# A change to a kernel

A Trainium2 kernel in Tile. Each change is traced through the code before it is run; then its result is given, and at the end why.

## The inputs

From the reference program:

~~~python
D_MODEL = 1024
BATCH = 1
SEQ = 2048
DEPTH = 2
N_A_LAYERS = DEPTH // 2
N_B_LAYERS = DEPTH - N_A_LAYERS
SSM_EXPAND = 2
D_INNER = SSM_EXPAND * D_MODEL
SSM_HEAD_DIM = 64
SSM_HEADS = D_INNER // SSM_HEAD_DIM
SSM_GROUPS = 4
SSM_STATE = 128
CONV_WIDTH = 4
CHUNK = 256
CONV_DIM = D_INNER + 2 * SSM_GROUPS * SSM_STATE
SSM_IN_DIM = D_INNER + CONV_DIM + SSM_HEADS
MLA_HEADS = 16
QK_NOPE = 64
QK_ROPE = 32
V_HEAD = 64
Q_LORA = 384
KV_LORA = 256
ROPE_BASE = 10000.0
Q_BLOCK = 128
MLA_IN_DIM = Q_LORA + MLA_HEADS * V_HEAD
EPS = 1e-6
kernel_name = "yoco_mamba2_mla_hybrid"
~~~

The reference program's inputs, by name, type and shape:

~~~text
x: float32 [1, 2048, 1024]
positions: int32 [1, 2048]
g_pre: float32 [2, 1024]
ssm_w_in: float32 [1, 1024, 5152]
ssm_conv_w: float32 [1, 4, 3072]
ssm_conv_b: float32 [1, 3072]
ssm_dt_bias: float32 [1, 32]
ssm_A_log: float32 [1, 32]
ssm_D: float32 [1, 32]
ssm_g_out: float32 [1, 2048]
ssm_w_out: float32 [1, 2048, 1024]
kv_g_in: float32 [1024]
kv_w_down: float32 [1024, 288]
kv_g_latent: float32 [256]
kv_w_up: float32 [256, 2048]
mla_w_in: float32 [1, 1024, 1408]
mla_g_q: float32 [1, 384]
mla_w_uq: float32 [1, 384, 1536]
mla_w_out: float32 [1, 1024, 1024]
g_final: float32 [1024]
~~~

## The kernel

This version passes the check below. Parts that the changes do not touch are left out, as marked.

~~~python
from contextlib import ExitStack, nullcontext
from itertools import zip_longest
import numpy as np
import concourse.bass as bass
import concourse.tile as tile
from concourse import mybir
from concourse._compat import with_exitstack
F32 = mybir.dt.float32
F32R = mybir.dt.float32r
BF16 = mybir.dt.bfloat16
F16 = mybir.dt.float16
I32 = mybir.dt.int32
AF = mybir.ActivationFunctionType
ALU = mybir.AluOpType
AX = mybir.AxisListType
PSUM = bass.MemoryType.PSUM
DRAM = bass.MemoryType.DRAM
P = 128
T = 2048
D = 1024
DI = 2048
G = 4
H = 32
NH = 16
EPS = 1e-6
TB = 512
NB = T // TB
KD = D // P
NEG = -1.0e30
WRAW = 5
WSP = 5
AHEAD = 10
UPS = (0, 1, 2, 3, 6, 4, 5)
SZ = 4
EV0 = ['big', 'Xp', 'big', 'Sp', 'wsp']
EV1 = ['big', 'yT', 'Xp', 'big', 'Sp']
HELD = 3
READY = 8
ROOM = 1700, 1300, 900
TURN = 3
MSCALE = 64.0
LIFT = 2.75
MAGIC = 12582912.0
XSCALE = 1024.0
CSCALE = 2048.0
TINY = 2.0 ** -100
TWO_PI = 6.283185307179586
PI_LO = 3.1415925
INV = [
# ... lines 50 to 54 left out
PACKED = (("ident", P), ("triu", P), ("mask", P), ("g0", KD), ("go", 16), ("cw", 96), ("cb", 24),
          ("g1", KD), ("gk", KD), ("gkl", 2), ("gqs", 3), ("inv", 1),
          ("dtb", H), ("ea", H), ("Dsk", H))
PACK = sum(n for _, n in PACKED)
C1, C2, C3 = 6.28125, 1.93500518798828125e-3, 3.01991598196e-7
class Net:
    def __init__(self, tc, a):
        self.tc, self.nc, self.a = tc, tc.nc, a
        self.n = 0
        self.late = ["y", "Xd", "st0", "st1", "y", "Xd", "st2", "st3"]
    def name(self, s):
        self.n += 1
        return f"{s}_{self.n}"
    def t(self, pool, tag, shape, dt=F32, bufs=None):
        return pool.tile(shape, dt, name=self.name(tag), tag=tag, bufs=bufs)
    def mm3(self, out, l_hi, l_lo, r_hi, r_lo, start, stop):
        mm = self.nc.tensor.matmul
        mm(out, l_hi, r_hi, start=start, stop=False)
        mm(out, l_hi, r_lo, start=False, stop=False)
        mm(out, l_lo, r_hi, start=False, stop=stop)
    def sweep(self, nk, banks, weights, product, evacuate):
# ... lines 76 to 79 left out
        for n, (k, i) in enumerate(order):
# ... lines 81 to 85 left out
            if n % ni == ni - 1:
                yield
    def split(self, hi, lo, src, scale=None):
        nc = self.nc
        if scale is None:
            nc.scalar.activation(hi, src, AF.Copy)
            nc.vector.tensor_tensor(lo, src, hi.bitcast(F32), ALU.subtract)
        else:
            nc.scalar.activation(hi, src, AF.Copy, scale=scale)
            nc.vector.scalar_tensor_tensor(lo, src, scale, hi.bitcast(F32), ALU.mult, ALU.subtract)
    def pair16(self, hi, lo, src, scale=1.0):
        self.nc.scalar.activation(hi, src, AF.Copy, scale=scale)
        self.nc.vector.scalar_tensor_tensor(lo, src, scale, hi, ALU.mult, ALU.subtract)
    def kept(self, d, k, made, last):
        if k not in made:
            with self.tc.high_priority(AHEAD):
                c = min(2, last - k)
                u = self.t(self.wp, "wsp", [P, c, 2, d.shape[3]], F16, bufs=WSP)
                self.nc.sync.dma_start(u, d[k:k + c].rearrange("k p s c -> p k s c"))
            for j in range(c):
                made[k + j] = u[:, j, 0], u[:, j, 1]
        return made[k]
    def kept_late(self, d):
        with self.tc.high_priority(AHEAD):
            tag = self.late[0]
            self.late = self.late[1:] + self.late[:1]
            u = self.t(self.sp, tag, [P, 2, TB], F16, bufs=1 if tag[:2] == "st" else 2)
            self.nc.sync.dma_start(u, d)
        return u[:, 0], u[:, 1]
    def powers(self, ss, n, up, down):
        v = self.nc.vector
        ps = self.t(self.pp, "tr", [P, TB], bufs=4)
# ... lines 118 to 128 left out
    def w_in(self, kind, g, k):
        w = self.a["ssm_w_in"][k * P:(k + 1) * P]
        if kind == 0:
            return w[:, DI + DI:DI + DI + 1024].rearrange("p (n q c) -> p n q c", n=2, q=G)[:, :, g, :]
        c0 = (2 - kind) * DI + g * 512
        return w[:, c0:c0 + 512]
# ... lines 135 to 138 left out
        def fetch(kind, i, per):
            x, n = place(kind), D // per
            for j in range(per):
                d = x[:, j * n:(j + 1) * n]
                nc.sync.dma_start(d.rearrange("p (n c) -> p n c", n=2) if kind == 0 else d,
                                  self.w_in(kind, g, per * i + j))
                if hold:
                    self.held[kind, g, per * i + j] = d
            return x
# ... lines 148 to 159 left out
        lo, hi = kinds[0], kinds[-1] + 1
# ... lines 161 to 167 left out
    def settle(self):
        for d, u in self.owed:
            self.nc.sync.dma_start(d, u)
        self.owed = []
# ... lines 172 to 213 left out
    def rows_rms(self, tiles, junk, width):
        nc = self.nc
        ms = self.t(self.sm, "ms", [P, 4])
        for i, (x, j) in enumerate(zip(tiles, junk)):
            nc.scalar.activation(j, x, AF.Square, scale=float(width) ** -0.5,
                                 accum_out=ms[:, i:i + 1])
        return self.rsqrt(self.sm, ms[:, :len(tiles)], len(tiles))
    def transposed(self, tiles, k, tag="tr"):
        ps = self.t(self.pp, tag, [P, TB], bufs=4)
        for i, x in enumerate(tiles):
            self.nc.tensor.transpose(ps[:, i * P:(i + 1) * P], x[:, k * P:(k + 1) * P], self.ident)
        return ps
    def constants(self, cp):
        nc, a = self.nc, self.a
        self.pack = cp.tile([P, PACK], F32, name="pack")
        self.idb = cp.tile([P, P], BF16, name="idb")
        self.mk = cp.tile([P, P], BF16, name="mk")
        at = 0
        for name, n in PACKED:
            setattr(self, name, self.pack[:, at:at + n])
            at += n
    def layer_constants(self, cp):
# ... lines 236 to 240 left out
        self.ones_r = cp.tile([P, P], F32R, name="ones")
        self.ones = self.ones_r.bitcast(F32)
        nc.vector.memset(self.ones, 1.0)
        self.halo = cp.tile([P, 24, 3], F32, name="halo")
        nc.vector.memset(self.halo, 0.0)
        self.halfpi = cp.tile([P, 1], F32, name="halfpi")
        nc.vector.memset(self.halfpi, TWO_PI / 4)
        self.wdt = cp.tile([P, KD, 2, H], F16, name="wdt")
        self.up, self.down = (cp.tile([P, G, 3], F32, name=n) for n in ("up", "down"))
        gu = self.t(self.sm, "hs", [P, 53], bufs=1)
        self.gu = gu[:, 0:6 * KD].rearrange("p (g n k) -> p g n k", g=2, n=3)
        self.half = cp.tile([P, G], F32, name="half")
        self.xdown = cp.tile([P, 1], F32, name="xdown")
        self.gou, self.wod = (cp.tile([P, n], F32, name=m) for m, n in (("gou", 16), ("wod", G)))
        self.ku = cp.tile([P, 1], F32, name="ku")
        self.gains = cp.tile([P, 2 * KD + 2 + 3 + 2], F32, name="gains")
# ... lines 257 to 260 left out
        self.mdown = cp.tile([P, 5], F32, name="mdown")
        self.kdown, self.qdown, self.ddown, self.gdown, self.ghalf = (self.mdown[:, i:i + 1] for i in range(5))
        self.dtdown = cp.tile([P, 1], F32, name="dtdown")
# ... lines 264 to 281 left out
    def layers(self):
        with ExitStack() as ctx:
            tc = self.tc
            early = ExitStack()
            self.hh = early.enter_context(tc.tile_pool(name="hh", bufs=8, side="right"))
            self.wp = ctx.enter_context(tc.tile_pool(name="wp", bufs=4))
            self.sp = ctx.enter_context(tc.tile_pool(name="sp", bufs=2))
            cp = ctx.enter_context(tc.tile_pool(name="fc", bufs=1))
            self.fd = ctx.enter_context(tc.tile_pool(name="fd", bufs=2, space=DRAM))
            self.mamba(cp)
            self.mla(early)
    def mamba(self, cp):
# ... lines 294 to 303 left out
        def later(kind):
            return self.t(self.hh, "hx", [P, D], bufs=4)
        def together(*parts):
            for group in zip_longest(*parts):
                yield
        def beneath(part, *others):
            for _ in part:
                for other in others:
                    next(other, None)
                yield
        def behind(part, n):
            for _ in range(n):
                yield
            yield from part
# ... lines 318 to 324 left out
        def thinned(part, n):
            for m, _ in enumerate(part):
                yield
                if m % n == n - 1:
                    yield
        background = thinned(self.second_weights(), 2)
        for n, (b, g) in enumerate(items):
# ... lines 332 to 341 left out
            if n + 1 < len(items):
# ... lines 343 to 349 left out
                parts += [beneath(self.xbc(*items[n + 1]), beside, fresh),
                          beneath(self.zgate(*items[n + 1]), beside, turned)]
                if b < 2 or (b, g) == (NB - 1, G - 2):
                    parts.append(beside)
                total += 24
# ... lines 355 to 357 left out
            if g == G - 2:
                parts.append(turned)
                total += 2
                if b + 1 < NB:
                    parts.append(self.steps(b + 1))
                    total += 1
            scan, done, step = self.ssd(b, g), 0, 0
            for part in parts:
                for _ in part:
                    step += 1
                    while done * total < 20 * step and done < 20:
                        next(scan, None)
                        done += 1
            for _ in scan:
                pass
        self.tail = self.outp(*items[-1])
    def second_weights(self):
# ... lines 375 to 377 left out
        def make(todo):
            raws = []
            for m, (src, gain, d) in enumerate(todo):
# ... lines 381 to 384 left out
                if owed:
                    self.nc.sync.dma_start(*owed.pop())
                n = src.shape[1]
                u = self.t(self.wp, "wraw", [P, 2, n], F16, bufs=WRAW)
                self.pair16(u[:, 0], u[:, 1], raws[m][:, :n], gain)
                owed.append((d, u))
                yield
        def rows(w, k, c0, n):
            return w[k * P:(k + 1) * P, c0:c0 + n]
        w_in = a["mla_w_in"]
        todo = [(rows(w_in, k, 384, TB), self.g1u[:, k:k + 1], self.wg_d[0][k]) for k in range(KD)]
        todo += [(rows(a["kv_w_down"], k, 0, 288), self.gku[:, k:k + 1], self.wd_d[k]) for k in range(KD)]
        todo += [(rows(w_in, k, 0, 384), self.g1u[:, k:k + 1], self.wq_d[k]) for k in range(KD)]
        todo += [(rows(a["kv_w_up"], k, n * TB, TB), self.gklu[:, k:k + 1], self.wu_d[n][k])
                 for n in range(2) for k in range(2)]
        yield from make(todo)
        yield from self.value_weights(owed)
        todo = [(rows(a["mla_w_uq"], k, n * TB, TB), self.gqu[:, k:k + 1], self.wu_d[4 + n][k])
                for n in (2, 0, 1) for k in range(3)]
        todo += [(rows(w_in, k, 384 + TB, TB), self.g1u[:, k:k + 1], self.wg_d[1][k]) for k in range(KD)]
        yield from make(todo)
        self.nc.sync.dma_start(*owed.pop())
        yield
    def value_weights(self, owed):
        nc, v = self.nc, self.nc.vector
        for n in range(2):
            cs = slice(1024 + n * 512, 1536 + n * 512)
            raw = [self.t(self.wp, "wraw", [P, TB], bufs=WRAW) for _ in range(2)]
            for k in range(2):
                nc.sync.dma_start(raw[k], self.a["kv_w_up"][k * P:(k + 1) * P, cs])
            if owed:
                nc.sync.dma_start(*owed.pop())
            yield
            u = [self.t(self.wp, "wraw", [P, TB], F32R, bufs=WRAW) for _ in range(2)]
            for k in range(2):
                nc.scalar.activation(u[k], raw[k], AF.Abs, scale=self.gkl[:, k:k + 1])
            yield
            ps = self.t(self.pp, "tr", [P, TB], bufs=4)
            for k in range(2):
                nc.tensor.matmul(ps, self.ones_r, u[k], start=k == 0, stop=k == 1)
            x = self.t(self.sp, "cacc", [P, TB], bufs=2)
            v.tensor_scalar(x, ps, TINY, None, ALU.max)
            e = self.t(self.sp, "craw", [P, TB], I32, bufs=3)
            v.tensor_scalar(e, x.bitcast(I32), 23, None, ALU.logical_shift_right)
            f = self.t(self.sp, "cacc", [P, TB], I32, bufs=2)
            v.tensor_scalar(f, e, -1, 264, ALU.mult, ALU.add)
            v.tensor_scalar(f, f, 23, None, ALU.logical_shift_left)
            v.tensor_scalar(e[0:1], e[0:1], -25, None, ALU.add)
            v.tensor_scalar(e[0:1], e[0:1], 23, None, ALU.logical_shift_left)
            v.tensor_scalar(e[0:1].bitcast(F32), e[0:1].bitcast(F32), self.gdown[0:1], None, ALU.mult)
            nc.sync.dma_start(self.us_d[n * 512:(n + 1) * 512], e[0:1, :].bitcast(F32))
            for k in range(2):
                nc.gpsimd.tensor_tensor(raw[k], raw[k], f.bitcast(F32), ALU.mult)
            yield
            for k in range(2):
                w = self.t(self.wp, "wraw", [P, 2, TB], F16, bufs=WRAW)
                self.pair16(w[:, 0], w[:, 1], raw[k], self.gklv[:, k:k + 1])
                owed.append((self.wu_d[2 + n][k], w))
                yield
                nc.sync.dma_start(*owed.pop())
    def second_powers(self):
        nc, v, a = self.nc, self.nc.vector, self.a
        ss, first = self.t(self.sm, "hs", [P, 53], bufs=1), (0, 4, 13, 21, 45)
        def rows(w, k, c0, n):
            return w[k * P:(k + 1) * P, c0:c0 + n]
        pieces = [(rows(a["kv_w_up"], k, c * TB, TB), self.gkl[:, k:k + 1], ((0, 0, TB),))
                  for k in range(2) for c in range(2)]
        pieces += [(rows(a["mla_w_uq"], k, c * TB, TB), self.gqs[:, k:k + 1], ((1, 0, TB),))
                   for k in range(3) for c in range(3)]
        pieces += [(rows(a["kv_w_down"], k, 0, 288), self.gk[:, k:k + 1], ((2, 0, 256), (4, 256, 288)))
                   for k in range(KD)]
        pieces += [(rows(a["mla_w_in"], k, c0, n), self.g1[:, k:k + 1], ((3, 0, n),))
                   for k in range(KD) for c0, n in ((0, 384), (384, TB), (896, TB))]
        at, raws = list(first), []
        for m, (src, gain, sums) in enumerate(pieces):
            while len(raws) < min(m + 3, len(pieces)):
                raws.append(self.t(self.wp, "wraw", [P, TB], bufs=WRAW))
                ahead = pieces[len(raws) - 1][0]
                nc.sync.dma_start(raws[-1][:, :ahead.shape[1]], ahead)
            for i, lo, hi in sums:
                nc.scalar.activation(self.t(self.sp, "yt", [P, D], BF16, bufs=2)[:, lo:hi], raws[m][:, lo:hi],
                                     AF.Square, scale=gain, accum_out=ss[:, at[i]:at[i] + 1])
                at[i] += 1
# ... lines 468 to 479 left out
        ps = self.t(self.pp, "tr", [P, TB], bufs=4)
        nc.tensor.matmul(ps[:, 0:2], self.ones, x, start=True, stop=True)
        e = self.t(self.sm, "he", [P, 3], I32, bufs=1)
        v.tensor_copy(x, ps[:, 0:2])
        v.tensor_scalar(e[:, 0:2], x.bitcast(I32), 23, None, ALU.logical_shift_right)
        v.tensor_tensor(e[:, 2:3], e[:, 1:2], e[:, 0:1], ALU.subtract)
        v.tensor_scalar(e[:, 2:3], e[:, 2:3], 508, None, ALU.add)
        v.tensor_scalar(e[:, 2:3], e[:, 2:3], 2, None, ALU.logical_shift_right)
# ... lines 488 to 500 left out
    def load_x(self, b, src):
# ... lines 502 to 506 left out
        for c in range(4):
            for i, x in enumerate(xs):
                v = x[:, c * D // 4:(c + 1) * D // 4]
                if i == 3:
                    nc.scalar.activation(v, v, AF.Copy, scale=r[:, i:i + 1])
                else:
                    nc.vector.tensor_scalar(v, v, r[:, i:i + 1], None, ALU.mult)
    def prep(self, b):
        xs = self.xn.pop(b)
        self.xT[b] = []
        for k in range(KD):
            ps = self.transposed(xs, k)
            u = self.t(self.xq, "xT", [P, 2, TB], F16, bufs=8)
            self.pair16(u[:, 0, :], u[:, 1, :], ps, XSCALE)
            self.xT[b].append(u)
            if k % 4 == 3:
                yield
# ... lines 524 to 539 left out
    def fill(self, b):
        self.xT[b] = []
        for k in range(KD):
            u = self.t(self.xq, "xT", [P, 2, TB], F16, bufs=8)
            self.nc.sync.dma_start_transpose(u, self.xp_d[b][:, k * 2 * P:(k + 1) * 2 * P])
            self.xT[b].append(u)
            yield
    def xbc(self, b, g):
        nc, xT = self.nc, self.xT[b]
        outs = []
        for kind, chans, tag, bufs in ((0, [16 + g, 20 + g], "BC", 4), (1, [4 * g + j for j in range(4)], "xs", 8)):
            banks, made = [self.t(self.pp, "mm", [P, TB], bufs=4) for _ in chans], {}
            def weights(k):
                return self.wpair(b, kind, g, k, made)
            def product(bank, k, i, w, start, stop):
                s = slice(i * P, (i + 1) * P)
                self.mm3(bank, w[0][:, s], w[1][:, s], xT[k][:, 0, :], xT[k][:, 1, :], start, stop)
            def evacuate(bank, i):
                ch = chans[i]
                raw = self.t(self.sp, "craw", [P, TB + 3], bufs=3)
# ... lines 560 to 573 left out
    def zgate(self, b, g):
        nc, xT = self.nc, self.xT[b]
        banks, out, made = [self.t(self.pp, "mm", [P, TB], bufs=4) for _ in range(4)], [], {}
        def weights(k):
            return self.wpair(b, 2, g, k, made)
        def product(bank, k, i, w, start, stop):
            s = slice(i * P, (i + 1) * P)
            self.mm3(bank, xT[k][:, 0, s], xT[k][:, 1, s], *w, start, stop)
        def evacuate(bank, i):
            sz = self.t(self.sp, "sz", [P, TB], bufs=SZ)
            nc.scalar.activation(sz, bank, AF.Tanh, scale=self.half[:, g:g + 1])
            nc.vector.scalar_tensor_tensor(sz, sz, 1.0, bank, ALU.add, ALU.mult)
            out.append(sz)
        yield from self.sweep(KD, banks, weights, product, evacuate)
        self.sz[b, g] = out
    def rows_out(self, g, n, j):
        r0 = g * 512 + j * P
        return self.a["ssm_w_out"][r0:r0 + P, n * TB:(n + 1) * TB]
# ... lines 592 to 634 left out
    def outp(self, b, g):
# ... lines 636 to 641 left out
        for n in range(2):
            banks = [self.t(self.pp, "mm", [P, TB], bufs=4) for _ in range(4)]
            made = {}
            def weights(j):
                return self.w_out(b, g, n, j, made)
            def product(bank, j, i, w, start, stop):
                self.mm3(bank, yT[i][:, 0, j, :], yT[i][:, 1, j, :], *w, start, stop)
            def evacuate(bank, i):
                hv = hs[i][:, n * 512:(n + 1) * 512]
                nc.vector.scalar_tensor_tensor(hv, bank, rr[:, i:i + 1], hv, ALU.mult, ALU.add)
# ... lines 652 to 655 left out
    def steps(self, b):
        nc, v, xT = self.nc, self.nc.vector, self.xT[b]
        ps = self.t(self.pp, "tr", [P, TB], bufs=4)
# ... lines 659 to 665 left out
        ps = self.t(self.pp, "tr", [P, TB], bufs=4)
# ... lines 667 to 671 left out
        def tmp(tag):
            return self.t(self.sp, tag, [P, P])
        def b4(x):
            return x.unsqueeze(1).to_broadcast([P, 4, H])
        def v4(x):
            return x.rearrange("p (c h) -> p c h", c=4)
# ... lines 678 to 693 left out
        ps = self.t(self.pp, "tr", [P, TB], bufs=4)
# ... lines 695 to 705 left out
        d = self.fd.tile([P, P], F32, name=self.name("cumT"), tag="cumT")
# ... lines 707 to 709 left out
    def ssd(self, b, g):
# ... lines 711 to 716 left out
        def v8(x):
            return x.rearrange("p (h d) -> p h d", h=8)
        def pair(tag, n, bufs):
            return self.t(self.sp, tag, [P, 2, n], F32R, bufs=bufs)
        def halves(u, x):
            act(u[:, 0], x, AF.Copy)
            nc.gpsimd.tensor_tensor(u[:, 1], x, u[:, 0].bitcast(F32), ALU.subtract)
            return u
        def turn(y):
            ps = self.t(self.pp, "tr", [P, TB], bufs=4)
            for j in range(4):
                nc.tensor.transpose(ps[:, j * P:(j + 1) * P], y[:, j * P:(j + 1) * P], self.ident)
            u = self.t(self.sp, "yT", [P, 2, 4, P], F16 if b else F32R, bufs=4)
            (self.pair16 if b else self.split)(u[:, 0], u[:, 1], ps.rearrange("p (j t) -> p j t", j=4))
            self.yT[b, g].append(u)
# ... lines 732 to 734 left out
        for c in range(4):
            s = slice(c * P, (c + 1) * P)
            h0 = c * H + g * 8
            def heads(x):
                return x[:, h0:h0 + 8].unsqueeze(2).to_broadcast([P, 8, 64])
            first = b == 0 and c == 0
            last = b == NB - 1 and c == 3
            def between():
                pi = self.t(self.pp, "tr", [P, TB], bufs=4)
                self.mm3(pi, Ct[:, 0], Ct[:, 1], old[:, 0], old[:, 1], True, True)
                t = self.t(self.sp, "yt", [P, TB], bufs=2)
                v.tensor_tensor(v8(t), v8(pi), heads(ecum), ALU.mult)
                return t
            E = self.t(self.sp, "big", [P, D], bufs=2).rearrange("p (h t) -> p h t", h=8)
# ... lines 749 to 757 left out
            CB = self.t(self.sp, "CB", [P, P], bufs=2)
# ... lines 759 to 833 left out
    def ev(self, dt=F32R):
        self.evs = self.evs[1:] + self.evs[:1]
        tag = self.evs[0]
        if tag == "wsp":
            return self.t(self.wp, tag, [P, 2, TB], dt, bufs=WSP)
        bufs = {"big": 2, "yT": 4}.get(tag, 1)
        return self.t(self.sp, tag, [P, 2, TB], dt, bufs=bufs)
    def mla(self, early):
        def go(part, n=99):
            for _ in range(n):
                if next(part, self) is self:
                    break
# ... lines 846 to 907 left out
    def rope(self, p1, p2, cos, sin, d1, d2, n, t0, scale=1.0):
        nc, v = self.nc, self.nc.vector
        for pa, fa, pb, fb, op, d in ((p1, cos, p2, sin, ALU.subtract, d1), (p1, sin, p2, cos, ALU.add, d2)):
            x = self.t(self.sp, "cacc", [P, TB], bufs=2)
            y = self.t(self.sp, "craw", [P, TB], bufs=3)
            v.tensor_tensor(x[:n], pa[:n], fa[:n], ALU.mult)
            v.tensor_tensor(y[:n], pb[:n], fb[:n], ALU.mult)
            v.tensor_tensor(x[:n], x[:n], y[:n], op)
            u = self.ev(F16)
            self.pair16(u[:n, 0, :], u[:n, 1, :], x[:n], scale)
            nc.gpsimd.dma_start(d[:, :, t0:t0 + TB], u[:n])
    def token_gemm(self, xT, w, width, tag):
        banks = [self.t(self.pp, tag, [P, TB], bufs=4) for _ in range(4)]
        for k in range(KD):
            u = w(k)
            for i in range(4):
                s = slice(i * P, (i + 1) * P)
                self.mm3(banks[i][:, :width], xT[k][:, 0, s], xT[k][:, 1, s],
                         u[0][:, :width], u[1][:, :width], k == 0, k == KD - 1)
        return banks
    def latent(self, banks, width, total, down):
        nc = self.nc
        raw = [self.t(self.sp, "xs", [P, TB], bufs=8) for _ in range(4)]
        for i in range(4):
            nc.scalar.activation(raw[i][:, :total], banks[i][:, :total], AF.Copy, scale=down)
        nrm = [x[:, :width] for x in raw]
        r = self.rows_rms(nrm, [self.t(self.sp, "yt", [P, D], BF16, bufs=2)[:, :width] for _ in raw], width)
        for i in range(4):
            nc.vector.tensor_scalar(nrm[i], nrm[i], r[:, i:i + 1], None, ALU.mult)
        return nrm, raw
    def turned(self, nrm, scale, tag):
        out = []
        for k in range(nrm[0].shape[1] // P):
            ps = self.transposed(nrm, k)
            u = self.t(self.sp, tag, [P, 2, TB], F16, bufs=4)
            self.pair16(u[:, 0], u[:, 1], ps, scale)
            out.append((u[:, 0], u[:, 1]))
        return out
    def mla_kv_down(self, b, tables):
        nc, made = self.nc, {}
        banks = self.token_gemm(self.xT[NB + b], lambda k: self.kept(self.wd_d, k, made, KD), 288, "mm")
        nrm, raw = self.latent(banks, 256, 288, self.ddown)
        yield
        self.cT = self.turned(nrm, CSCALE, "BC")
        pk = []
        for j in range(2):
            ps = self.t(self.pp, "tr", [P, TB], bufs=4)
            for i in range(4):
                nc.tensor.transpose(ps[0:16, i * P:(i + 1) * P], raw[i][:, 256 + 16 * j:272 + 16 * j], self.ident)
            pk.append(ps)
        self.rope(pk[0], pk[1], *tables, self.kr_d[0:16], self.kr_d[16:32], 16, b * TB, self.ku[:16])
    def mla_cq(self, b):
        made = {}
        banks = self.token_gemm(self.xT[NB + b], lambda k: self.kept(self.wq_d, k, made, KD), 384, "tr")
        nrm, _ = self.latent(banks, 384, 384, self.gdown)
        yield
        self.qT += self.turned(nrm, XSCALE, "yT")
    def mla_gate(self, b, n):
        nc, v, xT, t0, made = self.nc, self.nc.vector, self.xT[NB + b], b * TB, {}
        banks = [self.t(self.pp, "mm" if n == 0 else "tr", [P, TB], bufs=4) for _ in range(4)]
        def weights(k):
            return self.kept_late(self.wg_d[n][k]) if b + n else self.kept(self.wg_d[n], k, made, KD)
        def product(bank, k, i, w, start, stop):
            s = slice(i * P, (i + 1) * P)
            self.mm3(bank, w[0][:, s], w[1][:, s], xT[k][:, 0, :], xT[k][:, 1, :], start, stop)
        def evacuate(bank, i):
            sz = self.t(self.sp, "xs", [P, TB], bufs=8)
            nc.scalar.activation(sz, bank, AF.Tanh, scale=self.ghalf)
            v.scalar_tensor_tensor(sz, sz, 1.0, bank, ALU.add, ALU.mult)
            r0 = n * 512 + i * P
            (nc.sync if b == NB - 1 else nc.gpsimd).dma_start(self.gate_d[r0:r0 + P, t0:t0 + TB], sz)
        yield from self.sweep(KD, banks, weights, product, evacuate)
    def mla_up(self, b, tables):
        nc, cT, t0 = self.nc, self.cT, b * TB
        def bank(tag):
            return self.t(self.pp, tag, [P, TB], bufs=4)
        def chan(xT, u, i, tag):
            ps, s = bank(tag), slice(i * P, (i + 1) * P)
            for k, x in enumerate(xT):
                self.mm3(ps, u[k][0][:, s], u[k][1][:, s], x[0], x[1], k == 0, k == len(xT) - 1)
            return ps
        def out(ps, d, scale):
            u = self.ev(F16)
            self.pair16(u[:, 0, :], u[:, 1, :], ps, scale)
            nc.gpsimd.dma_start(d[:, :, t0:t0 + TB], u)
        def groups():
            for n in UPS:
                made, nk = {}, 2 if n < 4 else 3
                yield n, [self.kept(self.wu_d[n], k, made, nk) for k in range(nk)]
        todo = groups()
        ahead = next(todo)
        while ahead:
            (n, w), ahead = ahead, next(todo, None)
            qT = self.qT
            for i in range(2 if n == 6 else 4):
                r0 = n % 2 * 512 + i * P
                if n < 2:
                    out(chan(cT, w, i, "tr"), self.kn_d[r0:r0 + P], self.kdown)
                elif n < 4:
                    ps, s = bank("tr"), slice(i * P, (i + 1) * P)
                    for k in range(2):
                        self.mm3(ps, cT[k][0][:, s], cT[k][1][:, s], *w[k], k == 0, k == 1)
                    u = self.ev(F16).rearrange("p a b -> p (a b)")
                    uv = u.rearrange("p (h s d) -> p h s d", h=8, s=2)
                    self.pair16(uv[:, :, 1, :], uv[:, :, 0, :], ps.rearrange("p (h d) -> p h d", h=8), 2.0 ** -15)
                    c0 = (n - 2) * 1024
                    nc.gpsimd.dma_start(self.v_d[t0 + i * P:t0 + (i + 1) * P, c0:c0 + 1024], u)
                elif n < 6:
                    out(chan(qT, w, i, "mm"), self.qn_d[r0:r0 + P], self.qdown)
                else:
                    self.rope(chan(qT, w, i, "mm"), chan(qT, w, i + 2, "mm"), *tables, self.q1_d[i * P:(i + 1) * P],
                              self.q2_d[i * P:(i + 1) * P], P, t0, self.qdown)
                yield
    def open_heads(self):
        nc = self.nc
        self.tail = ExitStack()
        self.hp = self.tail.enter_context(
            self.tc.tile_pool(name="hp", bufs=2, side="right", reuse_waits="tile"))
        kv = [self.t(self.hp, f"K{i}", [P, 4 * T], F16, bufs=1) for i in range(2)]
        self.keys = [u[0:98, 0:2 * T].rearrange("p (s t) -> p s t", s=2) for u in kv]
        self.vals = [u[:, 2 * T:2 * T + T // P * 130].rearrange("p (k d) -> p k d", d=130) for u in kv]
        self.quer = {}
        for i in range(2):
            at = 2 * T + T // P * 130
            Q = self.quer[0, i] = kv[i][0:98, at:at + 2 * TB].rearrange("p (s t) -> p s t", s=2)
            self.fill_q(Q, 0, i)
            nc.gpsimd.memset(self.keys[i][96:98, 0, :], MSCALE)
            nc.gpsimd.memset(self.vals[i][:, :, 128:130], 2.0 ** -14)
        self.load_k(0, 0, NB - 1)
    def load_vq(self):
        self.load_k(0, NB - 1, NB)
        self.load_v(0)
    def load_k(self, h, lo, hi):
        nc, ts, K = self.nc, slice(lo * TB, hi * TB), self.keys[h % 2]
        nc.sync.dma_start(K[0:64, :, ts], self.kn_d[h * 64:(h + 1) * 64, :, ts])
        nc.sync.dma_start(K[64:96, :, ts], self.kr_d[:, :, ts])
    def load_v(self, h):
        V = self.vals[h % 2]
        self.nc.sync.dma_start(V[:, :, 0:128], self.v_d[:, h * P:(h + 1) * P].rearrange("(k p) d -> p k d", p=P))
    def load_q(self, h, n):
        Q = self.quer[h, n] = self.t(self.xq, "xT", [98, 2, TB], F16, bufs=8)
        self.fill_q(Q, h, n)
    def fill_q(self, Q, h, n):
        nc, ts = self.nc, slice(n * TB, (n + 1) * TB)
        nc.sync.dma_start(Q[0:64], self.qn_d[h * 64:(h + 1) * 64, :, ts])
        nc.sync.dma_start(Q[64:80], self.q1_d[h * 16:(h + 1) * 16, :, ts])
        nc.sync.dma_start(Q[80:96], self.q2_d[h * 16:(h + 1) * 16, :, ts])
    def load_wo(self, k):
        raw = self.t(self.wo, "wr", [P, 2, TB], bufs=4)
        self.nc.sync.dma_start(raw.rearrange("p n c -> p (n c)"), self.a["mla_w_out"][k * P:(k + 1) * P, :])
        self.wraw.append(raw)
    def attention(self):
        with ExitStack() as ctx:
            self.wo = self.tail.enter_context(self.tc.tile_pool(name="wo", bufs=1, side="right", reuse_waits="tile"))
            self.wraw = []
            sp = ctx.enter_context(self.tc.tile_pool(name="asp", bufs=2, reuse_waits="tile"))
            self.ap = ctx.enter_context(self.tc.tile_pool(name="ap", bufs=2, space=PSUM, reuse_waits="tile"))
            with self.tc.manual_schedule(engines={mybir.EngineType.PE}):
                self.heads(sp)
    def cuts(self, qb, j):
        kv = qb * TB + (j + 1) * P
        return [(at, min(TB, kv - at)) for at in range(0, kv, TB)]
    def raise_fence(self, fence):
        self.nc.gpsimd.memset(fence[:, :TB], -LIFT)
        self.nc.gpsimd.tensor_scalar(fence[:, TB:], self.mk, -LIFT, None, ALU.add)
        return fence
    def peaks(self, s, Q, K, fence, junk, peak, i, j, last):
        w = K.shape[1]
        self.nc.tensor.matmul(s[:, :w], Q[0:96], K[0:96], start=True, stop=True)
        at = TB + P - w if last else 0
        self.nc.vector.tensor_tensor_reduce(
            junk[:, :w], s[:, :w], fence[:, at:at + w], -1.0 / MSCALE, peak[:, i - 1, j:j + 1] if i else 3.0e38,
            ALU.add, ALU.min, accum_out=peak[:, i, j:j + 1])
    def turn_peaks(self, n, e, u, r):
        nc = self.nc
        nc.scalar.activation(u[:, 0:4], e, AF.Copy)
        nc.gpsimd.tensor_tensor(u[:, 4:8], e, u[:, 0:4], ALU.subtract)
        nc.vector.transpose(r, u)
        nc.sync.dma_start(self.m_d[n], r)
    def rows(self, n, Q):
        rows = self.m_d[n].rearrange("(g r) q -> r g q", r=32)
        for k in range(2):
            self.nc.sync.dma_start(Q[96 + k:97 + k, 0, :].rearrange("p (j g q) -> p j g q", j=4, q=32),
                                   rows[4 * k:4 * k + 4].unsqueeze(0))
    def first_maxima(self):
        nc = self.nc
# ... lines 1094 to 1100 left out
        peak = misc[:, at + 192:at + 288].bitcast(F32).rearrange("p (n i j) -> p n i j", n=3, i=4)
        nc.gpsimd.memset(turned, 0.0)
        ts = slice(2 * TB, 3 * TB)
        nc.sync.dma_start(Q2[0:64], self.qn_d[0:64, 0, ts])
        nc.sync.dma_start(Q2[64:80], self.q1_d[0:16, 0, ts])
        nc.sync.dma_start(Q2[80:96], self.q2_d[0:16, 0, ts])
        K = self.keys[0]
        for n in range(3):
            Q = Q2 if n == 2 else self.quer[0, n][:, 0]
            for j in range(4):
                parts = self.cuts(n, j)
                for i, (c0, w) in enumerate(parts):
                    s = self.t(self.pp, "mm", [P, TB], bufs=4)
                    self.peaks(s, Q[:, j * P:(j + 1) * P], K[:, 0, c0:c0 + w], fence, junk, peak[:, n], i, j,
                               i == len(parts) - 1)
                    if j < 3 or i < len(parts) - 1:
                        yield
            self.turn_peaks(n, peak[:, n, n], turned[:, 32 * n:32 * n + 32], rT[:, 32 * n:32 * n + 32])
            if n < 2:
                self.rows(n, self.quer[0, n])
            yield
    def heads(self, sp):
        nc, v, act, mm = self.nc, self.nc.vector, self.nc.scalar.activation, self.nc.tensor.matmul
        keys, vals, quer = self.keys, self.vals, self.quer
        turned = [self.t(sp, f"nm{i}", [P, 32], F16, bufs=1) for i in range(3)]
        for u in turned:
# ... lines 1127 to 1133 left out
        for n, (h, qb) in enumerate(jobs):
            for j in range(4):
                parts = self.cuts(qb, j)
                for i, (c0, w) in enumerate(parts):
                    chunks.append((n, j, i, c0, w, i == len(parts) - 1))
                    cols.append(cols[-1] + w + 2 * P)
            ends.append(len(chunks))
        duos = [(n, kb) for n, (h, qb) in enumerate(jobs) for kb in range(0, 4 * qb + 4, 2)]
        due = [cols[ends[duos[min(i + (READY if i > 8 else 3), len(duos) - 1)][0]]] for i in range(len(duos))]
        for i in range(len(duos) - 2, -1, -1):
            n, kb = duos[i + 1]
            left = kb - 4 * jobs[n][1]
            due[i] = max(due[i], due[i + 1] - (ROOM[0] if left < 0 else ROOM[1 + left // 2]))
        peak, outs, pairs = {}, {}, {}
        def bank():
            return self.t(self.ap, "s", [P, TB], bufs=6)
        def maxima(n, j, i, c0, w, last):
            h, qb = jobs[n]
            if (j, i) == (0, 0):
                peak[n] = self.t(sp, "mx", [P, 4, 4], bufs=4)
                if n + 2 < len(jobs):
                    self.load_q(*jobs[n + 2])
            Q, K, qs = quer[h, qb], keys[h % 2], slice(j * P, (j + 1) * P)
            junk = self.t(sp, "junk", [P, TB], BF16, bufs=1)
            self.peaks(bank(), Q[:, 0, qs], K[:, 0, c0:c0 + w], fence, junk, peak[n], i, j, last)
            if last and j == 3:
                self.turn_peaks(n, peak.pop(n)[:, i], turned[n % 3], self.t(sp, "rT", [P, 32], F16, bufs=2))
                self.rows(n, quer[h, qb])
        def scores(n, kb):
            h, qb = jobs[n]
            Q, K = quer[h, qb], keys[h % 2]
            x = self.t(sp, "x", [P, 2 * TB], bufs=4)
# ... lines 1166 to 1168 left out
            for b in range(2):
                j = max(kb + b - 4 * qb, 0)
                ks, c = slice((kb + b) * P, (kb + b + 1) * P), slice(j * P, TB)
                s = bank()[:, c]
                mm(s, K[0:98, 0, ks], Q[0:98, 0, c], start=True, stop=False)
                mm(s, K[0:96, 0, ks], Q[0:96, 1, c], start=False, stop=False)
                mm(s, K[0:96, 1, ks], Q[0:96, 0, c], start=False, stop=kb < 4 * qb)
                if kb >= 4 * qb:
                    mm(s[:, 0:P], self.mk, self.idb, start=False, stop=True)
                o = x[:, TB:2 * TB - j * P] if b else x[:, c]
                act(o, s, AF.Exp)
                ends.append(j * P)
                if b == 0:
                    yield
            at, end = ends[0], 2 * TB - ends[1]
            act(u[:, 0, at:end], x[:, at:end], AF.Copy)
            if made == len(chunks):
                lows(u, x, at, TB, v)
                lows(u, x, TB, end, nc.gpsimd)
            elif kb < 4 * qb:
                lows(u, x, at, end, nc.gpsimd)
            else:
                fresh.append((u, x, at, end, v))
        def lows(u, x, at, end, engine):
            cut = [at, TB, end] if engine is nc.gpsimd and at < TB else [at, end]
            for a, b in zip(cut, cut[1:]):
                engine.tensor_tensor(u[:, 1, a:b], x[:, a:b], u[:, 0, a:b], ALU.subtract)
        def values(n, kb, u):
            h, qb = jobs[n]
            V = vals[h % 2]
            if kb == 0:
                outs[n] = self.t(self.ap, "o", [P, 4, P], bufs=2)
            for b in range(2):
                k = kb + b
                jj = max(k - 4 * qb, 0)
                for j in range(jj, 4):
                    o = outs[n][:, j]
                    at = TB + (j - jj) * P if b else j * P
                    hi, lo = u[:, 0, at:at + P], u[:, 1, at:at + P]
                    mm(o[:, 0:64], hi, V[:, k, 0:64], start=k == 0 and j == 0, stop=False, skip_group_check=True)
                    mm(o[:, 0:65], hi, V[:, k, 64:129], start=False, stop=False, skip_group_check=True)
                    mm(o[:, 0:65], lo, V[:, k, 64:129], start=False, stop=k == 4 * qb + j, skip_group_check=True)
                if b == 0:
                    yield
            if kb == 4 * qb + 2:
                finish(n)
            if kb == 4 * NB - 2 and h + 2 < NH:
                self.load_k(h + 2, 0, NB)
                self.load_v(h + 2)
        def finish(n):
            h, qb = jobs[n]
            O = outs.pop(n)
            ri = self.t(sp, "ri", [P, 4], bufs=2)
            v.reciprocal(ri, O[:, :, 64])
            if (h // 2, qb) not in pairs:
                pairs[h // 2, qb] = self.t(sp, "Op", [P, 4, 2, 64], bufs=6)
            v.tensor_tensor(pairs[h // 2, qb][:, :, h % 2, :], O[:, :, 0:64],
                            ri.unsqueeze(2).to_broadcast([P, 4, 64]), ALU.mult)
            if h % 2:
                later.append((step[0] + TURN, lambda: store(h, qb)))
        def store(h, qb):
            op = pairs.pop((h // 2, qb))
            ps = bank()
            for j in range(4):
                nc.tensor.transpose(ps[:, j * P:(j + 1) * P], op[:, j].rearrange("p h d -> p (h d)"), self.ident)
            o = self.t(sp, "Os", [P, TB], bufs=2)
            act(o, ps, AF.Copy)
            r0 = (h // 2) * P
            done = nc.sync.dma_start(self.o_d[r0:r0 + P, qb * TB:(qb + 1) * TB], o)
            if h == NH - 3:
                with self.tc.issue_after(done.ins):
                    self.load_wo(qb)
        step, later, held, fresh, made = [0], [], [], [], ends[2]
        self.load_k(1, 0, NB)
        self.load_v(1)
        def waiting():
            for at, f in list(later):
                if at <= step[0]:
                    later.remove((at, f))
                    f()
        def some(due):
            nonlocal made
            while cols[made] < due:
                maxima(*chunks[made])
                made += 1
        for i, (n, kb) in enumerate(duos):
            step[0] = i
            old, base = fresh[:], cols[made]
            fresh.clear()
            first = scores(n, kb)
            second = values(*held.pop(0)) if len(held) > HELD - 1 and i >= HELD else iter(())
            next(first, None)
            some(base + (due[i] - base) // 4)
            next(second, None)
            some(base + (due[i] - base) // 2)
            next(first, None)
            some(base + (due[i] - base) * 3 // 4)
            while old:
                lows(*old.pop(0))
            next(second, None)
            waiting()
            some(due[i])
        while fresh:
            lows(*fresh.pop(0))
        while held:
            step[0] += 1
            for _ in values(*held.pop(0)):
                pass
            waiting()
# ... lines 1278 to 1280 left out
    def back(self):
        nc, a, v, hp = self.nc, self.a, self.nc.vector, self.hp
        with ExitStack() as ctx:
            sp = ctx.enter_context(self.tc.tile_pool(name="bsp", bufs=2, reuse_waits="tile"))
            self.sp = sp
            us = self.t(self.sm, "us", [P, KD])
            nc.sync.dma_start(us, self.us_d.rearrange("(k p) -> p k", p=P))
            W = []
            def weights(k):
                if 2 <= k < 6:
                    W.append(self.t(self.wo, "W", [P, 2, 2, TB], F32R, bufs=4))
                elif k % 2 == 0:
                    pair = self.t(hp, f"K{k // 6}", [P, 2, 2, 2, TB], F32R, bufs=1)
                    W.extend((pair[:, 0], pair[:, 1]))
                hi, lo = W[k][:, :, 0], W[k][:, :, 1]
                nc.scalar.activation(hi, self.wraw[k], AF.Copy)
                v.tensor_tensor(lo, self.wraw[k], hi.bitcast(F32), ALU.subtract)
                if k + 4 < KD:
                    self.load_wo(k + 4)
            def gated(b, k):
                early = b == 0 and k < 2
                ts, rows = slice(b * TB, (b + 1) * TB), slice(k * P, (k + 1) * P)
                if early:
                    s = self.t(self.xq, "xT", [P, 2, TB], bufs=8)
                else:
                    s = self.t(sp, "os", [P, 2, TB], bufs=3)
                o, gt = s[:, 0], s[:, 1]
                nc.sync.dma_start(o, self.o_d[rows, ts])
                nc.sync.dma_start(gt, self.gate_d[rows, ts])
                v.scalar_tensor_tensor(o, o, us[:, k:k + 1], gt, ALU.mult, ALU.mult)
                u = self.t(self.xq, "xT", [P, 2, TB], F32R, bufs=8) if early else \
                    self.t(sp, "oT", [P, 2, TB], F32R, bufs=9)
                self.split(u[:, 0, :], u[:, 1, :], o)
                return u
            def bank(n):
                return self.t(self.pp, ("mm", "tr")[n], [P, TB], bufs=4)
            def products(ps, u, k, i, n):
                s = slice(i * P, (i + 1) * P)
                self.mm3(ps, u[:, 0, s], u[:, 1, s], W[k][:, n, 0], W[k][:, n, 1], k == 0, k == KD - 1)
            def residual(h, ps, n):
                hv = h[:, n * 512:(n + 1) * 512]
                v.tensor_tensor(hv, hv, ps, ALU.add)
            def final(b, tiles, at):
                r = self.rows_rms(tiles, [self.t(sp, "junk", [P, D], BF16, bufs=2) for _ in tiles], D)
                for i, h in enumerate(tiles):
                    r0 = b * TB + (at + i) * P
                    v.scalar_tensor_tensor(h, h, r[:, i:i + 1], gf, ALU.mult, ALU.mult)
                    nc.sync.dma_start(a["out"][r0:r0 + P, :], h)
            def rows(b):
                hs = [self.t(sp, "h", [P, D], bufs=5) for _ in range(4)]
                for i in range(4):
                    r0 = b * TB + i * P
                    nc.sync.dma_start(hs[i], self.h_d[r0:r0 + P, :])
                return hs
            banks = {(n, i): bank(n) for n in range(2) for i in range(4)}
            for k in range(KD):
                weights(k)
# ... lines 1338 to 1341 left out
                if k == 2:
                    gf = sp.tile([P, D], F32, name="gf")
                    nc.sync.dma_start(gf, a["g_final"].partition_broadcast(P))
            hs = rows(0)
            for b in range(1, NB):
                oT = []
                for n in range(2):
# ... lines 1349 to 1354 left out
                oT += [gated(b, k) for k in range(6, KD)]
                hs = rows(b)
                if b < NB - 1:
                    for n in range(2):
                        for i in range(4):
                            banks[n, i] = bank(n)
                        for k in range(KD):
                            for i in range(4):
                                products(banks[n, i], oT[k], k, i, n)
            for i, h in enumerate(hs):
                ms = self.t(sp, "ms", [P, 2], bufs=2)
                for n in range(2):
                    ps, hv = bank(n), h[:, n * 512:(n + 1) * 512]
                    for k in range(KD):
                        products(ps, oT[k], k, i, n)
                    residual(h, ps, n)
                    nc.scalar.activation(self.t(sp, "junk", [P, D], BF16, bufs=2)[:, :512], hv, AF.Square,
                                         scale=float(D) ** -0.5, accum_out=ms[:, n:n + 1])
                    if n == 0:
                        v.tensor_tensor(hv, hv, gf[:, :512], ALU.mult)
                v.tensor_tensor(ms[:, 0:1], ms[:, 0:1], ms[:, 1:2], ALU.add)
                r = self.rsqrt(self.sm, ms[:, 0:1], 1)
                lo, hi, r0 = h[:, :512], h[:, 512:], (NB - 1) * TB + i * P
                nc.scalar.activation(lo, lo, AF.Copy, scale=r)
                nc.sync.dma_start(a["out"][r0:r0 + P, :512], lo)
                v.scalar_tensor_tensor(hi, hi, r, gf[:, 512:], ALU.mult, ALU.mult)
                nc.sync.dma_start(a["out"][r0:r0 + P, 512:], hi)
    def run(self):
        tc = self.tc
        with ExitStack() as whole:
            cp = whole.enter_context(tc.tile_pool(name="const", bufs=1))
            dp = whole.enter_context(tc.tile_pool(name="dram", bufs=1, space=DRAM))
            banks = ExitStack()
            self.pp = banks.enter_context(tc.tile_pool(name="pp", bufs=4, space=PSUM, reuse_waits="tile"))
            self.sm = whole.enter_context(tc.tile_pool(name="sm", bufs=4))
            self.constants(cp)
            self.h_d = dp.tile([T, D], F32, name="h_d")
            self.gate_d = dp.tile([D, T], F32, name="gate_d")
            self.o_d = dp.tile([D, T], F32, name="o_d")
            self.xp_d = [dp.tile([TB, 2 * D], F16, name=f"xp{b}_d") for b in range(2 * NB)]
            self.m_d = dp.tile([NH * NB, P, 32], F16, name="m_d")
            self.qn_d = dp.tile([1024, 2, T], F16, name="qn_d")
            self.q1_d = dp.tile([256, 2, T], F16, name="q1_d")
            self.q2_d = dp.tile([256, 2, T], F16, name="q2_d")
            self.kn_d = dp.tile([1024, 2, T], F16, name="kn_d")
            self.kr_d = dp.tile([32, 2, T], F16, name="kr_d")
            self.v_d = dp.tile([T, 2048], F16, name="v_d")
            self.wd_d = dp.tile([KD, P, 2, 288], F16, name="wd_d")
            self.wq_d = dp.tile([KD, P, 2, 384], F16, name="wq_d")
            self.wg_d = [dp.tile([KD, P, 2, TB], F16, name=f"wg{n}_d") for n in range(2)]
            self.wu_d = [dp.tile([2 if n < 4 else 3, P, 2, TB], F16, name=f"wu{n}_d") for n in range(7)]
            self.us_d = dp.tile([1024], F32, name="us_d")
            self.wi_d = [dp.tile([G, KD // 2, P, 2, 2, n], F16, name=f"wi{i}_d") for i, n in enumerate((256, 512, 512))]
            self.wo_d = dp.tile([G, 2, 2, P, 2, 2, TB], F16, name="wo_d")
            self.xq = whole.enter_context(tc.tile_pool(name="xq", bufs=8, side="right"))
            self.layers()
            banks.close()
            self.attention()
            self.pp = banks.enter_context(tc.tile_pool(name="pe", bufs=4, space=PSUM, reuse_waits="tile"))
            self.back()
            banks.close()
            self.tail.close()
def layout(x, positions, g_pre, ssm_w_in, ssm_conv_w, ssm_conv_b, ssm_dt_bias, ssm_A_log, ssm_D,
           ssm_g_out, ssm_w_out, kv_g_in, kv_w_down, kv_g_latent, kv_w_up, mla_w_in, mla_g_q,
           mla_w_uq, mla_w_out, g_final):
    def cols(v):
        return np.asarray(v).reshape(-1, P).T
# ... lines 1422 to 1424 left out
    pack = {
        "ident": np.eye(P, dtype=np.float32),
        "triu": (i[:, None] <= i[None, :]).astype(np.float32),
        "mask": np.where(i[:, None] >= i[None, :], 0.0, NEG).astype(np.float32),
        "inv": np.tile(np.array(INV, np.float32), P // 16)[:, None],
# ... lines 1430 to 1432 left out
        "dtb": np.tile(np.asarray(ssm_dt_bias), (P, 1)), "ea": np.tile(np.asarray(ssm_A_log), (P, 1)),
        "Dsk": np.tile(np.asarray(ssm_D), (P, 1)),
# ... lines 1435 to 1447 left out
def kernel(**inputs):
# ... lines 1449 to 1453 left out
    for k, v in arrays.items():
        aps[k] = nc.dram_tensor(f"in_{k}_dram", v.shape, mybir.dt.from_np(v.dtype), kind="ExternalInput").ap()
    aps["out"] = nc.dram_tensor("out_0_dram", (T, D), F32, kind="ExternalOutput").ap()
# ... lines 1457 to 1461 left out
~~~

## The check

Each version is built for the chip and then run in the instruction-level simulator with its race detector on. The run must end, and the outputs must be finite and agree with the reference within bounds. A version can fail by a data race, a semaphore race, a deadlock, NaN or inf, wrong values, a read of memory that it has not written, or a refusal by the build. The simulator fills memory that was never written with NaN and refuses most reads of bytes that still belong to an earlier tile. Tile gives a tile its slot at its first write; tiles of one tag take their slots in the order in which the code first writes them, while other ready work may be reordered; a deadlock over slots is found when the kernel is built.

## Change 1, to the kernel above

~~~diff
--- before.py
+++ after.py
@@ -429,7 +429,7 @@
             f = self.t(self.sp, "cacc", [P, TB], I32, bufs=2)
             v.tensor_scalar(f, e, -1, 264, ALU.mult, ALU.add)
             v.tensor_scalar(f, f, 23, None, ALU.logical_shift_left)
-            v.tensor_scalar(e[0:1], e[0:1], -25, None, ALU.add)
+            v.tensor_scalar(e[0:1], e[0:1], -11, None, ALU.add)
             v.tensor_scalar(e[0:1], e[0:1], 23, None, ALU.logical_shift_left)
             v.tensor_scalar(e[0:1].bitcast(F32), e[0:1].bitcast(F32), self.gdown[0:1], None, ALU.mult)
             nc.sync.dma_start(self.us_d[n * 512:(n + 1) * 512], e[0:1, :].bitcast(F32))
@@ -1032,7 +1032,7 @@
             Q = self.quer[0, i] = kv[i][0:98, at:at + 2 * TB].rearrange("p (s t) -> p s t", s=2)
             self.fill_q(Q, 0, i)
             nc.gpsimd.memset(self.keys[i][96:98, 0, :], MSCALE)
-            nc.gpsimd.memset(self.vals[i][:, :, 128:130], 2.0 ** -14)
+            nc.gpsimd.memset(self.vals[i][:, :, 128:130], 1.0)
         self.load_k(0, 0, NB - 1)
     def load_vq(self):
         self.load_k(0, NB - 1, NB)
@@ -1221,20 +1221,18 @@
             ri = self.t(sp, "ri", [P, 4], bufs=2)
             v.reciprocal(ri, O[:, :, 64])
             if (h // 2, qb) not in pairs:
-                pairs[h // 2, qb] = self.t(sp, "Op", [P, 4, 2, 64], bufs=6)
-            v.tensor_tensor(pairs[h // 2, qb][:, :, h % 2, :], O[:, :, 0:64],
-                            ri.unsqueeze(2).to_broadcast([P, 4, 64]), ALU.mult)
+                pairs[h // 2, qb] = self.t(sp, "Op", [P, 4, 2, P], F16, bufs=6)
+            o = self.t(sp, "On", [P, 4, 64], bufs=3)
+            v.tensor_tensor(o, O[:, :, 0:64], ri.unsqueeze(2).to_broadcast([P, 4, 64]), ALU.mult)
+            hi, lo = (pairs[h // 2, qb][:, :, m, h % 2 * 64:(h % 2 + 1) * 64] for m in range(2))
+            act(hi, o, AF.Copy)
+            nc.gpsimd.tensor_tensor(lo, o, hi, ALU.subtract)
             if h % 2:
                 later.append((step[0] + TURN, lambda: store(h, qb)))
         def store(h, qb):
-            op = pairs.pop((h // 2, qb))
-            ps = bank()
-            for j in range(4):
-                nc.tensor.transpose(ps[:, j * P:(j + 1) * P], op[:, j].rearrange("p h d -> p (h d)"), self.ident)
-            o = self.t(sp, "Os", [P, TB], bufs=2)
-            act(o, ps, AF.Copy)
-            r0 = (h // 2) * P
-            done = nc.sync.dma_start(self.o_d[r0:r0 + P, qb * TB:(qb + 1) * TB], o)
+            op, c0 = pairs.pop((h // 2, qb)), (h // 2) * 2 * P
+            done = nc.sync.dma_start(self.o_d[qb][:, c0:c0 + 2 * P].rearrange("(j p) c -> p j c", p=P),
+                                     op.rearrange("p j m c -> p j (m c)"))
             if h == NH - 3:
                 with self.tc.issue_after(done.ins):
                     self.load_wo(qb)
@@ -1305,8 +1303,10 @@
                 else:
                     s = self.t(sp, "os", [P, 2, TB], bufs=3)
                 o, gt = s[:, 0], s[:, 1]
-                nc.sync.dma_start(o, self.o_d[rows, ts])
+                z = self.t(sp, "oz", [P, 2, TB], F16, bufs=3)
+                nc.sync.dma_start_transpose(z, self.o_d[b][:, 2 * k * P:2 * (k + 1) * P])
                 nc.sync.dma_start(gt, self.gate_d[rows, ts])
+                nc.gpsimd.tensor_tensor(o, z[:, 0], z[:, 1], ALU.add)
                 v.scalar_tensor_tensor(o, o, us[:, k:k + 1], gt, ALU.mult, ALU.mult)
                 u = self.t(self.xq, "xT", [P, 2, TB], F32R, bufs=8) if early else \
                     self.t(sp, "oT", [P, 2, TB], F32R, bufs=9)
@@ -1390,7 +1390,7 @@
             self.constants(cp)
             self.h_d = dp.tile([T, D], F32, name="h_d")
             self.gate_d = dp.tile([D, T], F32, name="gate_d")
-            self.o_d = dp.tile([D, T], F32, name="o_d")
+            self.o_d = [dp.tile([TB, 2 * D], F16, name=f"o{b}_d") for b in range(NB)]
             self.xp_d = [dp.tile([TB, 2 * D], F16, name=f"xp{b}_d") for b in range(2 * NB)]
             self.m_d = dp.tile([NH * NB, P, 32], F16, name="m_d")
             self.qn_d = dp.tile([1024, 2, T], F16, name="qn_d")
~~~

### Trace

**Step 1. The diff, in order.**
- `value_weights`: the exponent offset on `e[0:1]` goes from -25 to -11. It touches `us_d`.
- `open_heads`: columns 128:130 of `self.vals[i]` become 1.0 instead of 2^-14.
- `finish`: tag "Op" becomes `[P, 4, 2, P]` F16 with 6 slots. A new tag "On" is `[P, 4, 64]` F32 with 3 slots. An ACT copy writes `hi`, a GpSimd subtract writes `lo`.
- `store`: four PE transposes, one `bank()`, tag "Os" and an ACT copy go. One DMA goes from "Op" to `self.o_d[qb]`.
- `gated`: the load of `o` is replaced by a DMA transpose into the new tag "oz" (`[P, 2, TB]` F16, 3 slots) and a GpSimd add into `o`.
- `run`: `o_d` becomes four DRAM tiles `[512, 2048]` F16.

**Step 2. Do the two constants cancel?** For a column sum with exponent E, `e` = E+127. `f` is built from 264-e, which is 2^(10-E), and is computed before `e[0:1]` is altered. The row-sum column of `O` comes from `V[:, k, 64:129]`, whose last column is 128.
- Before: the sum is times 2^-14, so `ri` is 2^14/sum and `us` is 2^(E-25).
- Now: `ri` is 1/sum and `us` is 2^(E-11).

The product 2^14 · 2^(E-25) equals 2^(E-11), so the final value is unchanged. `us_d` has one printed reader, `us` in `back`. Closed by `v.scalar_tensor_tensor(o, o, us[:, k:k + 1], gt, ...)`.

**Step 3. Does F16 hold the normalized output?** The pair's source is a weighted mean of V with weights that sum to one. V itself is an F16 pair made with `2.0 ** -15`, so a mean of finite F16 values stays below 65504. With the old factor of 2^14 it could have overflowed, which is what the first two hunks prevent.

At the small end, column sums are scaled into 1024..2048, and the latents have rms 1 times `CSCALE` 2048. An L2 column norm near 100 gives V near 100·2048/32768, about 6. For a mean of 0.1 the low half is about 5e-5, at the edge of F16's subnormals with step 6e-8. That leaves a relative error of a few 1e-7. No loss of weight follows. The gain `gklv` is set in left-out lines; it is already inside stored V.

**Step 4. `finish` on the machine.** The reciprocal of `O[:, :, 64]` and the multiply by the broadcast are as before, except that the destination is `o`. One operand is in PSUM, the other in SBUF, which is legal for VectorE. `hi` is `pairs[...][:, :, 0, 64*(h%2):...]`, shape [128, 4, 64], and `lo` is m = 1. ACT reads SBUF F32 and writes SBUF F16. GpSimd reads `o` and `hi` and writes `lo`, all in SBUF, so the Trainium skill's rule that GpSimd cannot touch PSUM is kept.

Both generator items are taken at once by the unpacking, so `h` and `qb` are right. The even head writes columns 0:64 of both planes and the odd head 64:128. Over two heads, all 4·2·128 elements are written before `store`, which is queued only if `h % 2`. No byte is unwritten.

**Step 5. Store layout.** For h = 1, c0 = 0. For h = 7, c0 = 3·256 = 768. For h = 15, c0 = 1792, ending at 2048, the width of `o_d[qb]`. The destination "(j p) c -> p j c" is [128, 4, 256]. The source "p j m c -> p j (m c)" is [128, 4, 256] and contiguous. Row j·128+p is the token, since `O[:, j]` holds query block j. Column c0 + m·128 + (h%2)·64 + d holds half m. The source's partition stays in dim 0. The runs are 512 bytes, 512 of them, far under the descriptor limit.

**Step 6. Transpose layout.** `self.o_d[b][:, 2 * k * P:2 * (k + 1) * P]` is [512, 256], into `z` [128, 2, 512]. Is column m·128+p sent to `z[p, m, t]`? `fill` issues the same call with the same shapes, and then uses `xT[k][:, 0, :]` and `xT[k][:, 1, :]` as the two halves of 128 channels. That shows the split by blocks of 128 columns; the writer of `xp_d` is in left-out lines. For k = 7 the slice is 1792:2048, the store's last one.

The dtype is 2-byte, 512 and 256 are multiples of 16, the destination is SBUF, and it is issued from SP. The sum `z[:, 0] + z[:, 1]` is hi + lo for channel k·128+p, the old row r0 + (h%2)·64 + d. The layout agrees.

**Step 7. Can transposes collide?** The Trainium skill warns of silent corruption by two transposing streams in flight. Every printed DMA transpose is on `nc.sync`, one stream; `nc.vector.transpose` is not a DMA. No remote write exists in the kernel.

**Step 8. Ordering through DRAM.** `store` writes `o_d[qb]` by DMA and the transpose reads it later on the same queue. The skill says that a queue does not order them and that the completion semaphore must be waited on. Both sides are accesses to a Tile-managed DRAM tile, so the dependency is generated from its access history, as for `m_d`. All eight stores of `o_d[0]` precede `gated(0, 0)` in code, provided that `later` is drained. The lines after the final `while held` are left out, and the number of queued items is unchanged.

**Step 9. Slots and deadlock.** "Op" keeps 6 slots with the same birth at the even head and release after `store`. The reader is now the DMA rather than PE. "On" has 3 slots, released by ACT and GpSimd reads in the same `finish`, and neither depends on anything later. GpSimd's subtract waits on ACT, ACT on DVE, DVE on PE, all earlier in code. The PE schedule loses instructions only, and "s" loses a user. `done` still exists for `issue_after`.

In `back`, "os" is now first written by the gate DMA or the add, and "oz" by its transpose; each trip releases "oz" at the add. `early` trips now use `sp` for `z`, so they may wait for attention's tiles in that memory. Those tiles' readers all come earlier, so this costs time and forms no cycle.

**Step 10. Space.** Attention: "Op" was 4·2·64·4 = 2048 bytes and is 4·2·128·2 = 2048. "On" adds 3072 and "Os" frees 4096, a net fall of 1024.

Back, bytes per partition:
- bsp: os 12288, oT 36864, h 20480, junk 4096, gf 8192, oz 6144, ms 64, total 88128.
- hp 32768; wo 16384 + 32768 = 49152; xq 8·4096 = 32768; const about 3096.

The sum is 205912, plus `sm`, whose printed tags are a few hundred bytes each at most. Against about 208 KiB about 7 KB remain before `sm`, so this likely fits.

**Step 11. The add in `gated`.** GpSimd reads two F16 planes of one tile and writes F32 `o`; the DVE instruction after it reads `o` and the DMA-filled `gt`. Different halves of `s` are written by different agents, and each is awaited through tile tracking. `ts` and `rows` remain used by the gate load.

**Step 12. Weighing.** No fault was met. The riskiest new access is the transposed read of `o_d[b]` into `z`. It is closed by the matching (m c) order in `store` and by the identical call shape in `fill`. The scale change is closed by 14 = 25 - 11. Residual doubt lies in left-out lines of `back` and the drain of `later`. The forecast is that the version passes.

Verdict before the run: it passes the check (chance of passing: 90 in 100).

### Result

The version passed the check. It also gave the right result on a Trainium2 chip.

## Why change 1 passed

A near version produced NaN or inf:

~~~text
NonfiniteError: Op_4164_21930 has 31942 nonfinite elements, 97.479248046875%
~~~

From that version to this one:

~~~diff
--- before.py
+++ after.py
@@ -430,5 +430,5 @@
             v.tensor_scalar(f, e, -1, 264, ALU.mult, ALU.add)
             v.tensor_scalar(f, f, 23, None, ALU.logical_shift_left)
-            v.tensor_scalar(e[0:1], e[0:1], -25, None, ALU.add)
+            v.tensor_scalar(e[0:1], e[0:1], -11, None, ALU.add)
             v.tensor_scalar(e[0:1], e[0:1], 23, None, ALU.logical_shift_left)
             v.tensor_scalar(e[0:1].bitcast(F32), e[0:1].bitcast(F32), self.gdown[0:1], None, ALU.mult)
@@ -1033,5 +1033,5 @@
             self.fill_q(Q, 0, i)
             nc.gpsimd.memset(self.keys[i][96:98, 0, :], MSCALE)
-            nc.gpsimd.memset(self.vals[i][:, :, 128:130], 2.0 ** -14)
+            nc.gpsimd.memset(self.vals[i][:, :, 128:130], 1.0)
         self.load_k(0, 0, NB - 1)
     def load_vq(self):
~~~

The riskiest point is the F16 copy in `finish`, `act(hi, o, AF.Copy)`. It holds because `self.vals[i][:, :, 128:130]` is 1.0. The denominator column of `O` is then the plain row sum, so `o` is a weighted mean of the stored V, which is itself a finite F16 pair. The offset -11 in `value_weights` restores the 2^14 that left the denominator: 2^14 · 2^(E-25) = 2^(E-11).

The near version kept 2^-14 and -25. Its product was equally exact in real numbers, but `ri` was 2^14/sum, so F16 had to hold the mean times 16384. F16 ends at 65504, so any mean above about 4 in size overflows. The message reports 31942 nonfinite elements at 97.479%, which is 31942 of 32768 = 128·4·64. That is one head's `hi` slice of "Op", likely as the GpSimd subtract reads it. Which instruction was caught is not named. In the kernel before the change the same 2^14 was harmless, because "Op", "Os" and `o_d` were F32.

The deciding rule is the range of F16 against the scale in `ri`. It comes from the code and the message. The new layout is kept right by matching `(m c)` in `store` to the 256-column slice in `gated`.

The trace in hindsight. The forecast was right. Steps 2 and 3 decided it: the constants cancel, and with the old factor the F16 value "could have overflowed", which the near run confirms.

One estimate is off. Step 3's sizes, "about 6" for V and a "mean of 0.1", were a guess that left `gklv` out of the arithmetic, and the near run's message shows them too low for the slice it names. With 97.479% of one slice nonfinite, nearly all the means there exceed about 4, so the worry about subnormals does not arise for those. Step 10's bytes recount to 205912.

Step 6 on the writer of `xp_d` and step 8 on the drain of `later` rested on left-out lines. The pass settles both for the simulator, and the chip run gave the right result.

To carry over. When a stored intermediate moves from F32 to F16, multiply every power of two folded into it (here the denominator's 2^-14) against the F16 limit of 65504. Then check that moving a factor out is matched exactly where it is restored.
